# A change to a kernel

A Trainium2 kernel in raw Bass. Each change is traced through the code before it is run; then its result is given, and at the end why.

## The inputs

From the reference program:

~~~python
D_MODEL = 1024
BATCH = 1
SEQ = 512
DEPTH = 2
N_A = DEPTH // 2
N_B = DEPTH - N_A
POOL_WINDOWS = (2, 4, 8, 16)
N_POOL_GROUPS = len(POOL_WINDOWS)
GROUP_CH = D_MODEL // N_POOL_GROUPS
HEAD_DIM = 64
N_Q_HEADS = D_MODEL // HEAD_DIM
N_KV_HEADS = 4
Q_PER_KV = N_Q_HEADS // N_KV_HEADS
WINDOW = 128
BLOCK = 128
ROPE_THETA = 10000.0
ATTN_SCALE = 1.0 / math.sqrt(HEAD_DIM)
NEG_INF = -1e30
D_FF = 2816
CONV_WIDTH = 3
RMS_EPS = 1e-6
N_MIXERS = 2
N_A_LAYERS = (DEPTH + 1) // 2
N_B_LAYERS = DEPTH // 2
NORM_EPS = 1e-5
D_FF_2 = 4 * D_MODEL
N_MOD = 6
S5_WIDTH = D_MODEL
S5_GROUP = 16
S5_GROUPS = S5_WIDTH // S5_GROUP
S5_STATE = 64
S5_CHUNK = 128
S5_DT_MIN = 0.001
S5_DT_MAX = 0.1
M2_D_INNER = 2 * D_MODEL
M2_HEADDIM = 64
M2_HEADS = M2_D_INNER // M2_HEADDIM
M2_GROUPS = 4
M2_HPG = M2_HEADS // M2_GROUPS
M2_STATE = 128
M2_CONV = 4
M2_CHUNK = 128
M2_CONV_DIM = M2_D_INNER + 2 * M2_GROUPS * M2_STATE
M2_IN_DIM = M2_D_INNER + M2_CONV_DIM + M2_HEADS
M2_DT_MIN = 0.001
def setup_inputs(seed=0):
    out = dict(first_inputs(seed))
    for name, value in second_inputs(seed + 1).items():
        if name != "x":
            out[name + "_2"] = value
    return out
def setup_inputs(seed=0):
    import zlib
    import numpy as np
    out = dict(_drawn_inputs(seed))
    spreads = {}
    factors = {'ffn_conv_b': 3.481,
     'norm_mix_g_2': 5.718,
     'norm_mlp_g_2': 3.869,
     's5_lambda_re_2': 64.0,
     's5_lambda_im_2': 64.0,
     's5_log_dt_2': 64.0,
     's5_b_re_2': 64.0,
     's5_b_im_2': 64.0,
     's5_c_re_2': 64.0,
     's5_c_im_2': 64.0,
     's5_b_glu_2': 8.0,
     'm2_conv_b_2': 43.194,
     'm2_d_2': 52.16,
     'm2_norm_g_2': 25.917}
    for name, (base, spread) in spreads.items():
        noise = np.random.default_rng([zlib.crc32(name.encode()), seed]).standard_normal(out[name].shape)
        drawn = base * np.exp(spread * noise) if base else spread * noise
        out[name] = jnp.asarray(drawn.astype(out[name].dtype))
    for name, factor in factors.items():
        out[name] = (out[name] * factor).astype(out[name].dtype)
    return out
~~~

## The kernel

This version passes the check below. Parts that the changes do not touch are left out, as marked.

~~~python
from contextlib import ExitStack, contextmanager
import numpy as np
import concourse.bass as bass
from concourse import mybir
P = 128
T = 512
D = 1024
DC = D // P
FF = 2816
FC = FF // P
FH = FC // 2
MC = 4 * D // P
# ... lines 13 to 68 left out
Q5 = 4
# ... lines 70 to 76 left out
POOL_SET = {name: k + 1 for k, name in enumerate(("ones", "planes", "s5", "rows180", "rows181"))}
# ... lines 78 to 86 left out
def norm_adds_table():
    table, n = [], 0
# ... lines 89 to 94 left out
H_AT = {"ffn0": 0, "kv": 16, "q": 32, "ffn1": 40, "s5_in": 56, "s5_glu": 72, "mlp0": 80, "m2": 96, "mlp1": 112}
# ... lines 96 to 98 left out
    def after(self, k=1):
        self.n += k
        return self.now()
# ... lines 102 to 116 left out
def build(nc, weights, ada, c_row, vecs, consts, x_in, x_rows, pos_in, s5_b, s5_c, out):
    f32, f32r, i32 = mybir.dt.float32, mybir.dt.float32r, mybir.dt.int32
    ALU, ACT, AX = mybir.AluOpType, mybir.ActivationFunctionType, mybir.AxisListType
    ADD, SUB, MUL, MAX = ALU.add, ALU.subtract, ALU.mult, ALU.max
    at = [16512]
    def place(name, cols, dt=f32, offset=None):
        if offset is None:
            offset, at[0] = at[0], at[0] + (cols * 4 + 31) // 32 * 32
        return nc.alloc_sbuf_tensor_at(name, [P, cols], dt, offset=offset)
    KB = 1024
    H0 = at[0]
    h_hi, h_lo = place("h_hi", DC * T, f32r), place("h_lo", DC * T, f32r)
    A0 = at[0]
# ... lines 130 to 136 left out
    tg, tv, gl = place("tg", 2 * T), place("tv", 2 * T), place("gl", 2 * T)
    sq, sqsum, rstd = place("sq", 2 * T), place("sqsum", T), place("rstd", T)
# ... lines 139 to 141 left out
    ident, perm, ones = place("ident", P), place("perm", P), place("ones", P)
    at[0] = (at[0] + 31) // 32 * 32
    W0 = at[0]
# ... lines 145 to 154 left out
    dd_hi, dd_lo = place("pool_d_hi", DC * T, f32r, offset=H0 + 14 * KB), place("pool_d_lo", DC * T, f32r, offset=A0 + 40 * KB)
    cosT, sinT = rstd, place("sin", T, offset=A0 + 54 * KB)
    kdup = place("kdup", 4 * (P + T), offset=A0 + 20 * KB)
    posi = place("posi", T, i32, offset=A0 + 28 * KB)
    v_tok = place("v_tok", (NB + 1) * 256, offset=A0 + 48 * KB)
    s_sb = place("s_sb", 2 * 1024, offset=A0)
    p_t = place("p_t", 2 * 1024, offset=A0 + 8 * KB)
    masks = place("masks", 4 * P, offset=A0 + 30 * KB)
    mx = place("mx", 6 * 8, offset=W0 + 5 * KB)
    band_r, unit_r = place("band_r", 2 * P, f32r, offset=W0 + 4 * KB), place("unit_r", P, f32r, offset=A0 + 53 * KB)
    q = f
    small = place("small", 32 * 32, offset=W0)
    b_c, c_c = place("s5_b", D, offset=A0 + 12 * KB), place("s5_c", D, offset=A0 + 16 * KB)
    plane5 = [[place(f"plane{u}{k}", D, offset=A0 + (32 + 8 * u + 4 * k) * KB) for k in range(2)] for u in range(2)]
    prod5 = [place("prod5", D, offset=A0), place("prod5_next", D, offset=A0 + 56 * KB)]
    cross5 = [place("cross5", D, offset=A0 + 8 * KB), place("cross5_next", D, offset=A0 + 60 * KB)]
    PLANE_PIECES = [(n, piece) for n in (1, 2, 3, 4) for piece in range(4)]
    def prod_of(n):
        return prod5[min(n, 1)]
    b_again = place("b_again", D, offset=A0 + 28 * KB)
    bt_re = place("bt_re", D, offset=S0 + 16 * KB)
    bt_im = [place("bt_im0", T, offset=A0 + 22 * KB), place("bt_im1", T, offset=A0 + 54 * KB)]
# ... lines 177 to 186 stand in the diff
    par_dram = nc.dram_tensor("par5_dram", (DC * P, PAR5), f32, kind="Internal").ap()
    tab_dram = nc.dram_tensor("tab5_dram", (DC * P, D), f32, kind="Internal").ap()
    xbc = place("xbc", XC * T, offset=A0 + 32 * KB)
    dt_v, dt_e, dt_l, dt_w, dt_z, acs_row, dt_row = (place(f"dt{k}", T, offset=A0 + 2 * k * KB)[0:32, :] for k in range(7))
    acs_part = [place(f"acs_part{k}", T, f32r, offset=A0 + (14 + 2 * k) * KB)[0:32, :] for k in range(2)]
    y_tok, y_scaled = place("y_tok", T, offset=S0), place("y_scaled", T, offset=S0 + 2 * KB)
    y_off, z_gate = place("y_off", T, offset=S0 + 4 * KB), place("z_gate", T, offset=S0 + 6 * KB)
    xdt, x_skip = place("xdt", T, offset=S0 + 8 * KB), place("x_skip", T, offset=S0 + 10 * KB)
    acs_t, dt_t, decay, ea_t = (place(f"tok{k}", P, offset=S0 + 12 * KB + 512 * k) for k in range(4))
    prev, xdtd = place("prev", T, offset=S0 + 14 * KB), place("xdtd", T, offset=S0 + 16 * KB)
# ... lines 197 to 199 left out
    lmat = [place("lmat", 2 * T, offset=A0 + 24 * KB), place("lmat_far", 2 * T, offset=F0)]
    rows18 = [place("rows18", 2 * T, f32r, offset=A0 + 28 * KB), place("rows18_far", 2 * T, f32r, offset=F0 + 8 * KB)]
    cdec, causal = place("cdec", P, offset=W0), place("causal", P, offset=W0 + 512)
    cols18 = [place(f"cols18{k}", P, f32r, offset=W0 + 2 * KB + 512 * k) for k in range(2)]
    one_col, y_ss, y_std = (place(n, 1, offset=W0 + 3 * KB + 32 * k) for k, n in enumerate(("one_col", "y_ss", "y_std")))
    small32 = place("a_exp_col", 1, offset=W0 + 3 * KB + 96)[0:32, :]
# ... lines 206 to 225 left out
    ps = nc.psum_tensor("ps", [P, 8 * T], f32).__enter__()
    def bank(b, cols=T, p0=0, p1=P, off=0):
        return ps[p0:p1, b * T + off:b * T + off + cols]
# ... lines 229 to 263 left out
    def v(name, col=0, p=P):
        a, n = VECS[name]
        if isinstance(col, int):
            assert col < n
            return vec[0:p, a + col:a + col + 1]
        return vec[0:p, bass.ds(col + a, 1)]
    def vs(name, lo, hi, p=P):
        a, _ = VECS[name]
        return vec[0:p, a + lo:a + hi]
    def chunk(t, c, n=1):
        return t[:, c * T:(c + n) * T] if isinstance(c, int) else t[:, bass.ds(c * T, n * T)]
    def as3(ap, a):
        return ap.rearrange("p (a b) -> p a b", a=a)
    sems = {}
    def sem(name):
        if name not in sems:
            sems[name] = nc.semaphore(name).__enter__()
        return sems[name]
# ... lines 282 to 296 left out
    x_ready, dve_step = sem("x_ready"), sem("dve_step")
# ... lines 298 to 309 left out
    def _(sp):
        tokens = lambda b: sp.dma_start(x_tok[:, b * D:(b + 1) * D], x_rows[b * P:(b + 1) * P, :]).then_inc(sem(f"tok_landed{b}"), 16)
        gains = VECS["kv_norm"][0]
        sp.dma_start(band[:, :], consts[:, BAND:BAND + 4 * BW + 64]).then_inc(sem("band_landed"), 16)
# ... lines 314 to 316 left out
        def load(width):
            u = g.n % 2
            src = weights[bass.ds(g.now() * P, P), 0:width]
            sp.dma_start(raw[:, u * TILE:u * TILE + width], src).then_inc(raw_landed[u], 16)
            g.after()
        def next_load(width):
            sp.wait_ge(w_split, g.parts(2))
            load(width)
        def par_load(j):
            if j >= 4:
                sp.wait_ge(sem("y5_done"), j - 3)
# ... lines 328 to 335 stand in the diff
                sp.wait_ge(tile_done, tile_at(FIRST["s5_in"] - 1))
                sp.wait_ge(sem("plane_stored0"), 32 * 3)
                sp.wait_ge(sem("plane_stored1"), 32 * 2)
                sp.wait_ge(sem("bt_stored"), 48 * 4)
                for k in range(4):
                    sp.wait_ge(sem(f"tab_stored{k}"), 32)
                for j in range(3):
                    par_load(j)
                    tab_load(j)
# ... lines 345 to 366 left out
            for _ in range(tiles - 2 * pairs):
                if g.n >= 2:
                    sp.wait_ge(w_split, g.parts(2))
                load(width)
            if name == "pool":
                sp.dma_start(vec[:, 0:gains], vecs[:, 0:gains]).then_inc(sem("ident_landed"), 16)
                sp.dma_start(ident[:, :], consts[:, 0:P]).then_inc(sem("ident_landed"), 16)
                load(TILE)
                sp.dma_start(x[:, :], x_in).then_inc(sem("vec_landed"), 16)
                sp.dma_start(vec[:, gains:], vecs[:, gains:]).then_inc(sem("vec_landed"), 16)
                sp.dma_start(posi[:, :], pos_in).then_inc(sem("tables_landed"), 16)
                sp.dma_start(perm[:, :], consts[:, P:2 * P]).then_inc(sem("tables_landed"), 16)
                sp.dma_start(masks[:, :], consts[:, 2 * P + 64:UPPER]).then_inc(sem("tables_landed"), 16)
        for h in range(2):
            for c in range(0, DC, 2):
                sp.wait_ge(sem("y_ready"), h * DC + c + 2)
                sp.dma_start(as3(out[:, c * T:(c + 2) * T], 2)[:, :, h * TH:(h + 1) * TH],
                             as3(chunk(x, c, 2), 2)[:, :, h * TH:(h + 1) * TH]).then_inc(sem("y_stored"), 16)
        sp.wait_ge(sem("y_stored"), 16 * DC)
    @block.tensor
    def _(pe):
# ... lines 388 to 411 left out
        def half_tile(t, h, banks, k_chunks, outs, hi, lo, ready, at, by_k, rest=None):
# ... lines 413 to 447 left out
        def in_pair(names, outs, hi, lo, base, at, banks=None, late=None):
            before = starts(names[0])
            for h in range(2):
                for t in range(2):
                    u, e = (g.n + t) % 2, EMPTY[names[t]]
                    if h == 0:
                        pe.wait_ge(w_split, 2 * (g.n + t + 1))
                        if t and before:
                            pe.wait_ge(acc_free[before], freed[before][names[0]])
                        if e:
                            pe.wait_ge(acc_free[e], fr[e].now(1))
                            fr[e].after()
                    last = half_tile(t, h, banks[t] if banks else (2 * u, 2 * u + 1), DC, outs[t], hi, lo, (h_ready, base + h * DC), at, True)
                    if h:
                        last.then_inc(tile_done, 1)
            g.after(2)
        def phase(name, k_chunks, outs, hi, lo, ready, base, then=None, first=0, last=0):
# ... lines 465 to 524 left out
        SECOND = {(1, 0, 6): sum_of[1], (0, 1, 0): spread_of[1]}
# ... lines 526 to 554 left out
        pe.wait_ge(sem("pool_set"), POOL_SET["ones"])
# ... lines 556 to 606 left out
        def key_block(h, k):
            hi, lo = KV_IN[h]
            o = (g.n % 2) * TILE
            pe.wait_ge(h_ready, H_AT["kv"] + h * DC + k + 1)
# ... lines 611 to 656 left out
        def scores(j):
# ... lines 658 to 673 left out
            for hh in range(4):
                h = 4 * gkv + hh
                p0, c0, k0 = 64 * (h % 2), (h // 2) * T + n * P, gkv * (P + T) + n * P
# ... lines 677 to 680 left out
        def query_part(t, m, at={}):
# ... lines 682 to 685 left out
            for k in range(DC):
                if k in at:
                    at[k]()
                if t == m == 0:
                    pe.wait_ge(h_ready, H_AT["q"] + k + 1)
# ... lines 691 to 783 left out
        def feature5(m):
            u = g.n % 2
            pe.wait_ge(w_split, 2 * g.n + m % 2 + 1)
            pe.wait_ge(sem("u_ready"), m - 3 if m < 6 else m - 1)
            for k in range(DC):
                last = products(bank(m % 2), u * TILE + ((m % 2) * DC + k) * P, chunk(h_hi, k), chunk(h_lo, k), k == 0, k == DC - 1)
            if m % 2 == 0:
                last.then_inc(sem("even_done"), 1)
            else:
                last.then_inc(tile_done, 1)
                g.after()
        def inputs5(j):
            b = par5[j % 4]
            pe.wait_ge(sem(f"par_landed{j % 4}"), 16 * (j // 4 + 1))
            pe.wait_ge(sem("u_ready"), j + 1)
            if j:
                pe.wait_ge(sem("rot_in"), j)
            for part in range(2):
                for r in range(Q5):
                    for i in range(4):
                        rows, o = slice(32 * i, 32 * i + 32), (Q5 - 1 - r) * 2 * P + part * P
                        last = nc.tensor.matmul(bank(4 + i, P, off=part * P), b[rows, o:o + P], f[rows, j * T + r * P:j * T + (r + 1) * P],
                                                start=(r == 0), stop=(r == Q5 - 1))
            last.then_inc(sem("v_psum"), 1)
        def kernels5(j):
# ... lines 809 to 824 stand in the diff
                                 f[:, j * T:(j + 1) * T - lag * P], start=(lag == 0), stop=False)
            pe.wait_ge(sem("t_re"), j + 1)
            pe.wait_ge(sem("t_im"), j + 1)
            for r in range(Q5):
                for part in range(2):
# ... lines 830 to 846 stand in the diff
                kernels5(j + 2)
        pe.wait_ge(sem("y5_read"), DC - 1)
        phase("s5_glu", DC, 2, h_hi, h_lo, h_ready, H_AT["s5_glu"], last=2)
        out_pair("s5_glu", DC, 2, h_hi, h_lo, SINGLE_OUT)
        def mlp(layer):
            ab = 4 * FH + 2 * MH * layer
            hb, name = H_AT[f"mlp{layer}"], f"mlp{layer}_in_a"
            in_pair((name, name), (2, 2), h_hi, h_lo, hb, SINGLE_IN)
            phase(name, DC, 2, h_hi, h_lo, h_ready, hb, first=2)
            phase(f"mlp{layer}_out_a", MH, 1, a_hi, a_lo, a_ready, ab)
            phase(f"mlp{layer}_in_b", DC, 2, h_hi, h_lo, h_ready, hb)
# ... lines 858 to 860 left out
        in_pair(("m2_dt", "m2_bc"), (1, 2), h_hi, h_lo, H_AT["m2"], {(0, 0, 6): sum_of[1], (1, 0, 3): spread_of[1]})
        pe.wait_ge(sem("m2_act"), M2_STEP["dt_copied"])
        phase("m2_bc", DC, 2, h_hi, h_lo, h_ready, H_AT["m2"], first=1)
        def rows_turned(s):
# ... lines 865 to 867 left out
            for k_, row in enumerate((acs_row, dt_row)):
                for c in range(NB):
                    last = nc.tensor.transpose(bank(6, 32, off=k_ * P + c * 32), row[:, c * P:(c + 1) * P], ident[0:32, 0:32])
# ... lines 871 to 999 left out
    def _(act):
# ... lines 1001 to 1038 left out
        def square(src, dst, **scaled):
            if C["sq"].n > 1:
                act.wait_ge(sq_added, C["sq"].now(1))
# ... lines 1042 to 1057 left out
        def split_halves(h, chunks, dst, shift=None):
            for c in chunks:
# ... lines 1060 to 1062 left out
                nc.scalar.activation(halved(dst, c, h), tg[:, s * TH:(s + 1) * TH], ACT.Identity, bias=0.0 if shift is None else shift(c)).then_inc(h_hi_done, 1)
# ... lines 1064 to 1086 left out
        def stream_squares(h, *chunks):
            for c in chunks:
                if h or c >= 4:
                    act.wait_ge(sem("start_pe"), START_STEP[f"k{h}_sum{c - 4}" if c >= 4 else f"k0_sum{c + 4}"])
                nc.scalar.activation(tg[:, c % 4 * TH:(c % 4 + 1) * TH], halved(x, c, h), ACT.Square).then_inc(sem("start_act"), 1)
# ... lines 1092 to 1148 left out
        def split_norm(dst, shift=None, at=None):
            for c in range(DC):
# ... lines 1151 to 1154 left out
                nc.scalar.activation(chunk(dst, c), chunk(tg, c % 2), ACT.Identity, bias=b).then_inc(h_hi_done, 1)
# ... lines 1156 to 1160 left out
        act.wait_ge(sem("pool_set"), POOL_SET["ones"])
# ... lines 1162 to 1228 left out
        nc.scalar.activation(sv(0), vs("log_dt", 0, 32), ACT.Exp).then_inc(sem("s5_dt"), 1)
# ... lines 1230 to 1237 left out
        def rope_sines(s):
            if s == 5:
                act.wait_ge(sem("angles"), 1)
                nc.scalar.activation(cosT[:, :], sinT[:, :], ACT.Sin, scale=0.5).then_inc(sem("half_sin"), 1)
                nc.scalar.activation(chunk(tv, 1), sinT[:, :], ACT.Sin).then_inc(sem("full_sin"), 1)
        def ffn(layer):
            wcol, bcol = 3 * 2 * FC * layer, 2 * FC * layer
            hidden = Count()
            def conv_glu(u):
# ... lines 1247 to 1253 left out
                nc.scalar.activation(chunk(gl, u), chunk(tg, u), ACT.Gelu_apprx_tanh).then_inc(gelu_done, 1)
# ... lines 1255 to 1272 left out
            def transposed5(s):
# ... lines 1274 to 1280 left out
                nc.scalar.activation(bt_re[:, :], ps[:, 6 * T:8 * T], ACT.Copy).then_inc(sem("b5_copied"), 1)
# ... lines 1282 to 1291 left out
            def tables5(s):
                for j in ((0, 1), (2, 3), (4,), (5,), (6,), (7,))[s]:
                    t = table5[j % 4]
                    cos, sin = t[:, 0:T], t[:, T:2 * T]
                    act.wait_ge(sem("turns"), j + 1)
                    nc.scalar.activation(cos, sin, ACT.Sin, scale=3.1415925).then_inc(sem("half5"), 1)
                    nc.scalar.activation(sin, sin, ACT.Sin, scale=6.283185)
                    act.wait_ge(sem("half5"), j + 1)
                    nc.scalar.activation(cos, cos, ACT.Square).then_inc(sem("square5"), 1)
                    act.wait_ge(sem("square5"), j + 1)
                    nc.scalar.activation(cos, cos, ACT.Identity, scale=-2.0, bias=1.0).then_inc(sem("table5"), 1)
# ... lines 1303 to 1344 left out
        act.wait_ge(sem("pool_set"), POOL_SET["planes"])
# ... lines 1346 to 1359 left out
        def query_raw(t, m):
# ... lines 1361 to 1366 left out
            nc.scalar.activation(chunk(tg, m), bank(6 + m), ACT.Copy).then_inc(qraw, 1)
        def copy_weights(j):
# ... lines 1369 to 1375 left out
            nc.scalar.activation(p_t[:, (j % 2) * 1024 + lo:(j % 2) * 1024 + 1024], ps[:, b0 * T + lo:(b0 + 2) * T], ACT.Copy).then_inc(sem("pt_copied"), 1)
# ... lines 1377 to 1468 left out
        def feature5(m):
            if m % 2 == 0 and m >= 4:
                act.wait_ge(sem("even_done"), EVEN5 + m // 2 - 1)
            else:
                act.wait_ge(tile_done, tile_at(g.n))
            if m % 2:
                g.after()
            nc.scalar.activation(by_token(chunk(f, m)), in_order(bank(m if m < 4 else m % 2)), ACT.Copy).then_inc(sem("u_ready"), 1)
        def kernels5(j):
# ... lines 1478 to 1480 left out
            for i in range(4):
                rows = slice(32 * i, 32 * i + 32)
                nc.scalar.activation(as3(k5[j % 2], Q5)[rows, :, rows], as3(bank(2 + (j + 1) % 2, P, 32 * i, 32 * i + 32), Q5),
                                     ACT.Copy).then_inc(sem("k5_copied"), 1)
# ... lines 1485 to 1490 left out
        act.wait_ge(sem("pool_set"), POOL_SET["s5"])
# ... lines 1492 to 1518 left out
        def glu(u):
            j = oc.now()
            nc.scalar.activation(chunk(tg, u), bank(2 * u), ACT.Identity, bias=v("b_glu", j)).then_inc(sem("glu_pre"), 1)
            nc.scalar.activation(chunk(tv, u), bank(2 * u + 1), ACT.Sigmoid, bias=v("b_glu", j + DC)).then_inc(sem("glu_pre"), 1)
# ... lines 1523 to 1527 left out
        def gate_half(t, h):
# ... lines 1529 to 1534 left out
            nc.scalar.activation(halved(tv, u, h), bank(2 * u + 1, TH, off=h * TH), ACT.Sigmoid, bias=v("b_glu", j + DC)).then_inc(sem("glu_pre"), 1)
# ... lines 1536 to 1540 left out
        def mlp(layer):
            ar = Count(4 * FH + 2 * MH * layer)
            rsq = Count(2 * MH * layer)
            def relu(u):
                act.wait_ge(a_ready, ar.now(2))
                nc.scalar.activation(chunk(tg, u), bank(2 * u), ACT.Relu)
                nc.scalar.activation(chunk(tv, u), bank(2 * u + 1), ACT.Relu).then_inc(acc_free["act"], 1)
# ... lines 1548 to 1566 left out
                    tiles(f"mlp{layer}_out_b", squares, (oc, 1), (xw, 1), (C["sq"], 1), splits="last", last=2)
# ... lines 1568 to 1585 left out
        def conv_silu(u):
# ... lines 1587 to 1592 left out
            nc.scalar.activation(chunk(xbc, xc.now()), chunk(tg, u), ACT.Silu).then_inc(sem("xbc_done"), 1)
            act.wait_ge(acc_free["dve"], fd.after())
            nc.scalar.activation(chunk(xbc, xc.now() + 1), chunk(tv, u), ACT.Silu).then_inc(sem("xbc_done"), 1)
# ... lines 1596 to 1692 left out
    def _(dve):
        g, split = Count(), Count()
        C = {k: Count() for k in ("norm", "spread", "hp", "half", "step", "hi", "lo", "conv", "a_hi", "x", "qraw", "ada", "landed")}
        def mark(ins):
            ins.then_inc(dve_step, 1)
            return C["step"].after()
        def split_lo(parts=(0, 1)):
            if 0 in parts:
                if split.n >= total:
                    return
                split.after()
            u = (split.n - 1) % 2
            for part in parts:
                dve.wait_ge(w_hi_done, split.parts(1 - part))
                o = slice(u * TILE + part * TILE // 2, u * TILE + (part + 1) * TILE // 2)
                nc.vector.tensor_tensor(w_lo[:, o], raw[:, o], w_hi[:, o].bitcast(f32), SUB).then_inc(w_split, 1)
        def ada_product():
            dve.wait_ge(ada_landed, C["landed"].after(16))
            dve.wait_ge(sem("mod_kept"), C["ada"].now() + 1)
            for m in range(2):
                w = ada_w[:, m * D:(m + 1) * D]
                ins = nc.vector.scalar_tensor_tensor(w, w, 1.0, cond[:, :], MUL, MUL, accum_out=mod_at[:, m:m + 1])
# ... lines 1715 to 1751 left out
        def norm_half(h, gains, dst_hi, dst_lo, shift=None, between={}):
# ... lines 1753 to 1755 left out
            for c in range(DC + 2):
# ... lines 1757 to 1760 left out
                if c >= 2:
                    dve.wait_ge(h_hi_done, C["hi"].after())
                    dst, hi = halved(dst_lo, c - 2, h), halved(dst_hi, c - 2, h).bitcast(f32)
                    if shift is None:
                        ins = nc.vector.tensor_tensor(dst, tmp(c - 2), hi, SUB)
                    else:
                        ins = nc.vector.scalar_tensor_tensor(dst, tmp(c - 2), shift(c - 2), hi, ADD, SUB)
# ... lines 1768 to 1772 left out
        def post_halves(h, chunks, gains, src=None, ready=None, rstd_all=None):
            steps = []
            for i in range(len(chunks) + 1):
# ... lines 1776 to 1780 left out
                if i:
                    xc = halved(x, chunks[i - 1], h)
                    dve.wait_ge(dve_step, steps[i - 1])
# ... lines 1784 to 1810 left out
        def low_part(dst, src, gain_col, hi):
            dve.wait_ge(h_hi_done, C["hi"].after())
            C["lo"].after()
            nc.vector.scalar_tensor_tensor(dst, src, gain_col, hi.bitcast(f32), MUL, SUB).then_inc(h_ready, 1)
        def stream_halves(h, post, between):
            steps = []
            for i in range(DC + 2):
# ... lines 1818 to 1820 left out
                if 1 <= i <= DC:
                    xc = halved(x, i - 1, h)
                    dve.wait_ge(dve_step, steps[i - 1])
# ... lines 1824 to 1858 left out
        def norm_x(gains, dst_hi, dst_lo, shift=None, halves=False, at=None):
            two = lambda ap: as3(ap, 2) if halves else ap
            rs = as3(bank(NORM, 3 * T), 2)[:, :, 0:TH] if halves else bank(NORM)
            def lo(c):
# ... lines 1863 to 1865 left out
                if shift is None:
                    ins = nc.vector.tensor_tensor(*args, chunk(dst_hi, c).bitcast(f32), SUB)
                else:
                    ins = nc.vector.scalar_tensor_tensor(*args, shift(c), chunk(dst_hi, c).bitcast(f32), ADD, SUB)
# ... lines 1870 to 1879 left out
        def post_norm(gain_name, col):
            norm_rstd()
            steps = []
            for c in range(DC + 1):
# ... lines 1884 to 1886 left out
                if c:
                    dve.wait_ge(dve_step, steps[c - 1])
                    nc.vector.tensor_tensor(chunk(x, c - 1), chunk(x, c - 1), chunk(f, c - 1), ADD).then_inc(x_ready, 1)
        dve.wait_ge(sem("band_landed"), 16)
        for b in range(NB):
            dve.wait_ge(sem("start_act"), START_STEP[f"std{b}"])
            dve.wait_ge(dve_step, mark(nc.vector.reciprocal(rcol[:, b:b + 1], rcol[:, b:b + 1])))
            ins = nc.vector.tensor_scalar(band_tok[b][:, :], band[:, 0:4 * BW], rcol[:, b:b + 1], None, MUL)
            if b == 0:
                dve.wait_ge(dve_step, mark(ins))
                ins = nc.vector.tensor_scalar(as3(band_tok[0][:, :], 4)[:, :, 0:16], as3(band[:, 4 * BW:], 4), rcol[:, 0:1], None, MUL)
            ins.then_inc(sem("start_dve"), 1)
        def pool_w_lo(grp):
# ... lines 1900 to 1905 left out
            ins = nc.vector.tensor_tensor(w_lo[:, o], raw[:, o], w_hi[:, o].bitcast(f32), SUB)
# ... lines 1907 to 1911 left out
        for c in range(DC):
            dve.wait_ge(sem("pool_dhi"), c + 1)
            nc.vector.scalar_tensor_tensor(chunk(dd_lo, c), bank(c), v("mix_pre", c), chunk(dd_hi, c).bitcast(f32), MUL, SUB).then_inc(pool_d, 1)
        g.after()
        dve.wait_ge(dve_step, at_gain)
# ... lines 1917 to 1939 left out
        def chain(ins):
            dve.wait_ge(dve_step, mark(ins))
# ... lines 1942 to 1988 left out
        RE, NIM = S5_ROWS["lam_re"], S5_ROWS["lam_nim"]
        CR, CI = S5_ROWS["coef_re"], S5_ROWS["coef_im"]
# ... lines 1991 to 2037 left out
        def complex5(n, raw, p_row, q_row, ops, prod, cross, re_done, planes, part=None):
            wide = lambda row: sv(row).rearrange("p (a o) -> p a o", o=1).broadcast_to([P, 32, 16])
            re, im = as3(raw[:, 0:T], 32), as3(raw[:, T:2 * T], 32)
            p_, q_ = wide(p_row), wide(q_row)
            if part in (None, 0):
# ... lines 2043 to 2045 left out
                nc.vector.tensor_tensor(as3(prod[:, T:2 * T], 32), im, q_, MUL).then_inc(sem("prod5"), 1)
# ... lines 2047 to 2051 left out
            if part in (None, 2):
                planes()
                for half in range(2):
                    rows, cols = slice(64 * half, 64 * half + 64), slice(16 * half, 16 * half + 16)
                    ins = nc.vector.tensor_tensor(as3(plane_of(n)[1], 32)[rows, :, cols], as3(cross[:, 0:T], 32)[rows],
# ... lines 2057 to 2061 left out
        def early5(n, piece):
            raw, rows, ops = (b_c, (CR[0], CI[0]), (SUB, ADD)) if n == 0 else (c_c, (RE[n - 1], NIM[n - 1]), (ADD, SUB))
            p_, q_ = (sv(row).rearrange("p (a o) -> p a o", o=1).broadcast_to([P, 32, 16]) for row in rows)
            re, im = as3(raw[:, 0:T], 32), as3(raw[:, T:2 * T], 32)
            prod, cross = prod_of(n), cross5[min(n, 1)]
            def add_blocks(dst, src, op, made):
                dve.wait_ge(sem("pool_set"), POOL_SET["planes"])
                if n >= 2:
                    dve.wait_ge(sem(f"plane_stored{n % 2}"), 32 * (n // 2))
                for half in range(2):
                    rows, cols = slice(64 * half, 64 * half + 64), slice(16 * half, 16 * half + 16)
                    ins = nc.vector.tensor_tensor(as3(dst, 32)[rows, :, cols], as3(src[:, 0:T], 32)[rows], as3(src[:, T:2 * T], 32)[rows], op)
                ins.then_inc(made, 1)
            if piece == 0:
                nc.vector.tensor_tensor(as3(prod[:, 0:T], 32), re, p_, MUL)
                nc.vector.tensor_tensor(as3(prod[:, T:2 * T], 32), im, q_, MUL).then_inc(sem("prod5"), 1)
# ... lines 2078 to 2083 left out
            else:
                dve.wait_ge(dve_step, cross_made[n])
# ... lines 2086 to 2092 left out
        def turns5(j):
            t = table5[j % 4]
            cos, sin = t[:, 0:T], t[:, T:2 * T]
# ... lines 2096 to 2101 left out
            nc.vector.tensor_tensor(sin, sin, cos, SUB).then_inc(sem("turns"), 1)
# ... lines 2103 to 2116 left out
        def ffn(layer):
            wcol = 3 * 2 * FC * layer
            hidden = Count()
            def conv_glu(u):
                j = hidden.now()
                for s in (1, 2):
                    for m, t in ((0, tg), (1, tv)):
                        if s == 1:
                            dve.wait_ge(conv_pre, C["conv"].after())
                        else:
                            dve.wait_ge(dve_step, C["step"].now(1 - m))
                        ins = nc.vector.scalar_tensor_tensor(
# ... lines 2129 to 2136 left out
                nc.vector.tensor_tensor(chunk(a_lo, slot.now()), chunk(gl, u), chunk(a_hi, slot.now()).bitcast(f32),
                                        SUB).then_inc(a_ready, 1)
# ... lines 2139 to 2148 left out
            for half in "ab":
# ... lines 2150 to 2152 left out
                if half == "a":
                    if layer == 0:
                        angles5()
                    else:
                        dve.wait_ge(a_ready, 2 * FH * layer + FH)
                        chain(nc.vector.memset(gl[:, :], 0.0))
                        nc.vector.memset(sq[:, :], 0.0).then_inc(sem("late_zero"), 1)
# ... lines 2160 to 2171 left out
                    tiles(f"ffn{layer}_out_b", add_out, (out_chunk, 1), splits="last", then=more_turns5 if layer else constants5, last=2)
# ... lines 2173 to 2177 left out
            if layer:
                second_norm(add_half, post, lambda c: gain[:, c:c + 1], h_hi, h_lo, lambda c: mod[:, c:c + 1], (sem("tab_stored2"), sem("tab_stored3")))
# ... lines 2180 to 2197 left out
        nc.vector.scalar_tensor_tensor(sinT[:, :], chunk(tv, 1), v("rope_sign"), bank(NORM), MUL, MUL).then_inc(sem("angles"), 1)
        dve.wait_ge(sem("angles"), 2)
        def rope(b, m, src, dst):
# ... lines 2201 to 2205 left out
            nc.vector.tensor_tensor(dst, chunk(tv, m), chunk(gl, m), ADD).then_inc(sem("rope_done"), 1)
# ... lines 2207 to 2235 left out
        def output_lo(j):
            dve.wait_ge(sem("o_hi"), {HELD: HELD, HELD + 1: HELD + 1}.get(j, j + HELD + 2 if j < HELD else j + HELD) + 1)
            src = held(j) if j < HELD else as3(bank(output_bank(j), 256), 2)
            nc.vector.tensor_tensor(head_block(h_lo, j), src, head_block(h_hi, j).bitcast(f32), SUB).then_inc(sem("o_split"), 1)
# ... lines 2240 to 2277 left out
        split_lo()
        post_halves(0, (6, 7), post)
        rstd_of(0)
        split_lo()
        rstd_on_all()
        norm_half(0, pre, h_hi, h_lo, None, {6: split_lo})
        rstd_of(1)
        split_lo()
        rstd_on_all()
        post_halves(1, range(DC), post)
        rstd_of(1)
        rstd_on_all()
        norm_half(1, pre, h_hi, h_lo)
        g.after(6)
        dve.wait_ge(sem("plane_stored0"), 32 * 3)
        dve.wait_ge(sem("plane_stored1"), 32 * 2)
        dve.wait_ge(sem("cond_ready"), 2)
        ffn(1)
        def next_tile():
# ... lines 2297 to 2366 stand in the diff
            dve.wait_ge(sem("glu_pre"), gp_.after(2))
            chain(nc.vector.tensor_tensor(chunk(tg, u), chunk(tg, u), chunk(tv, u), MUL))
            xx = chunk(x, oc.now())
            nc.vector.scalar_tensor_tensor(xx, chunk(tg, u), mod[:, bass.ds(oc.now() + 16, 1)], xx, MUL, ADD).then_inc(acc_free["dve"], 1)
            oc.after()
        modulation(0, 32, "norm_mlp")
        tiles("s5_glu", glu, (oc, 1), (gp_, 2), (C["step"], 1), splits="last", last=2)
        def glu_half(t, h):
            free, u = evacuated(t, h)
            dve.wait_ge(sem("glu_pre"), gp_.after(2))
            chain(nc.vector.tensor_tensor(halved(gl, u, h), halved(gl, u, h), halved(tv, u, h), MUL))
# ... lines 2378 to 2380 left out
        def mlp(layer):
            fa = Count(freed["act"][f"mlp{layer}_in_a"])
            def squared(u):
                dve.wait_ge(acc_free["act"], fa.after())
                for t in (tg, tv):
                    nc.vector.tensor_tensor(chunk(t, u), chunk(t, u), chunk(t, u), MUL).then_inc(sem("relu_sq"), 1)
                for t in (tg, tv):
                    dve.wait_ge(a_hi_done, C["a_hi"].after())
                    nc.vector.tensor_tensor(chunk(a_lo, hc.now()), chunk(t, u), chunk(a_hi, hc.now()).bitcast(f32), SUB).then_inc(a_ready, 1)
# ... lines 2390 to 2433 left out
        def conv4(u):
            for s in (1, 2, 3):
                for m, t in ((0, tg), (1, tv)):
                    if s == 1:
                        dve.wait_ge(conv_pre, C["conv"].after())
                    else:
                        dve.wait_ge(dve_step, C["step"].now(0 if s == 3 and m else 1))
                    ins = nc.vector.scalar_tensor_tensor(
# ... lines 2442 to 2473 left out
        def decay_parts(s):
            if s == 0:
                dve.wait_ge(sem("m2_act"), M2_STEP["acs_hi_done"])
                nc.vector.tensor_tensor(acs_part[1], acs_row, acs_part[0].bitcast(f32), SUB).then_inc(sem("m2_dve"), 1)
            elif s == 2:
                dve.wait_ge(sem("m2_act"), M2_STEP["rows_copied"])
                dve.wait_ge(sem("m2_pe"), M2_STEP["alast_done"])
                nc.vector.scalar_tensor_tensor(decay[:, :], bank(7, P), float(D), acs_t[:, :], MUL, SUB).then_inc(sem("m2_dve"), 1)
# ... lines 2482 to 2568 left out
    def _(gp):
# ... lines 2570 to 2584 left out
        def add_chunks(n, then=None):
# ... lines 2586 to 2598 left out
        def second_adds(f_first, then=None):
# ... lines 2600 to 2625 left out
        gp.memset(zero_r[:, :].bitcast(f32), 0.0).then_inc(sem("pool_set"), 1)
# ... lines 2627 to 2634 left out
        def real5(n, prod, plane, op):
            gp.wait_ge(sem("prod5"), n + 1)
            for half in range(2):
                rows, cols = slice(64 * half, 64 * half + 64), slice(16 * half, 16 * half + 16)
                ins = gp.tensor_tensor(as3(plane[:, :], 32)[rows, :, cols], as3(prod[:, 0:T], 32)[rows], as3(prod[:, T:2 * T], 32)[rows], op)
            ins.then_inc(sem("plane_re"), 1)
        def ffn(layer):
            def product(s, load):
# ... lines 2643 to 2645 left out
                gp.tensor_tensor(chunk(gl, u), chunk(gl, u), chunk(tv, u), MUL).then_inc(prod_done, 1)
# ... lines 2647 to 2678 left out
        ins.then_inc(sem("pool_set"), 1)
        gp.wait_ge(sem("pool_set"), POOL_SET["planes"])
# ... lines 2681 to 2690 left out
        for part in range(2):
# ... lines 2692 to 2697 left out
        zero(C["norm"].after(), slice(0, TH))
        add_halves(0, *range(DC))
        add_halves(1, 4, 5)
        C["norm"].after()
        add_halves(1, 6, 7, 0, 1, 2, 3)
        zero(C["norm"].after(), slice(TH, T))
        add_halves(1, *range(DC))
        C["norm"].after()
        ffn(1)
        gp.wait_ge(sem("tab_stored1"), 32)
        gp.wait_ge(norm_sum_done, C["norm"].n)
        gp.memset(gl[:, :], 0.0)
# ... lines 2710 to 2715 stand in the diff
        def rows_zeroed(k):
            gp.memset(rows18[k][:, :].bitcast(f32), 0.0).then_inc(sem("pool_set"), 1)
            gp.wait_ge(sem("pool_set"), POOL_SET[f"rows18{k}"])
        gp.wait_ge(h_ready, H_AT["m2"] + 2 * DC)
        for k in range(2):
            gp.memset(cols18[k][:, :].bitcast(f32), 0.0)
        rows_zeroed(0)
        gp.dma_start(causal[:, :], consts[:, UPPER:UPPER + P]).then_inc(sem("causal_landed"), 16)
        for k in range(2):
            gp.dma_start(cols18[k][0:2, :], consts[0:2, ONE_ROWS:ONE_ROWS + P].bitcast(f32r)).then_inc(sem("const18"), 16)
# ... lines 2726 to 2744 left out
        def carry(i):
            gp.wait_ge(dve_step, off_scaled[i])
            gp.wait_ge(sem("xdt_done"), i + 1)
            gp.tensor_tensor(y_off[:, :], y_off[:, :], x_skip[:, :], ADD).then_inc(sem("m2_pool"), 1)
        def y_low(i):
            gp.wait_ge(sem("y_hi"), i + 1)
            gp.tensor_tensor(y_block(a_lo, i), as3(y_scaled[:, :], 4), y_block(a_hi, i).bitcast(f32), SUB).then_inc(sem("y_lo"), 1)
# ... lines 2752 to 2793 left out
    at = [0]
# ... lines 2795 to 2897 left out
    ins = arrays(inputs)
# ... lines 2899 to 2905 left out
~~~

## The check

Each version is built for the chip and then run in the instruction-level simulator with its race detector on. The run must end, and the outputs must be finite and agree with the reference within bounds. A version can fail by a data race, a semaphore race, a deadlock, NaN or inf, wrong values, a read of memory that it has not written, or a refusal by the build. The simulator fills memory that was never written with NaN and refuses most reads of bytes that still belong to an earlier tile.

## Change 1, to the kernel above

~~~diff
--- before.py
+++ after.py
@@ -177,10 +177,9 @@
     table5 = [place("table5", D, offset=A0 + 24 * KB), gl, tg, tv]
     par5 = [place(f"par5{k}", PAR5, offset=A0 + 9 * k * KB) for k in range(4)]
     tab5 = [place(f"tab5{k}", D, offset=A0 + (36 + 4 * k) * KB) for k in range(3)]
-    v5 = [[place(f"v5_{k}{part}", T, offset=A0 + (48 + 6 * part + 2 * k) * KB) for part in range(2)] for k in range(3)]
-    x5 = [tv[:, 0:T], tv[:, T:2 * T]]
-    t5 = [[place("t5_re", T, offset=A0 + 60 * KB)[:, :], place("t5_im", T, offset=A0 + 62 * KB)[:, :]], [sq[:, 0:T], sq[:, T:2 * T]]]
-    p5 = [tg[:, 0:T], tg[:, T:2 * T]]
+    v5 = [place(f"v5_{k}", 2 * T, offset=A0 + (48 + 4 * k) * KB) for k in range(3)]
+    t5 = [place("t5", 2 * T, offset=A0 + 60 * KB), sq]
+    skip = place("skip5", 32 * DC, offset=W0 + 4 * KB)
     k5 = [gl[:, 0:T], gl[:, T:2 * T]]
     decay5 = [sqsum, rstd]
     PLANES5 = 10
@@ -328,8 +327,7 @@
             sp.dma_start(par5[j % 4][:, :], par_dram[j * P:(j + 1) * P, :]).then_inc(sem(f"par_landed{j % 4}"), 16)
         def tab_load(j):
             if j >= 3:
-                sp.wait_ge(sem("t_re"), j - 2)
-                sp.wait_ge(sem("t_im"), j - 2)
+                sp.wait_ge(sem("turned_out"), j - 2)
             sp.dma_start(tab5[j % 3][:, :], tab_dram[j * P:(j + 1) * P, :]).then_inc(sem(f"tab_landed{j % 3}"), 16)
         for name, tiles, width, _ in PHASES:
             if name == "s5_glu":
@@ -809,16 +807,21 @@
             b = par5[j % 4]
             if j >= 3:
                 pe.wait_ge(sem("y5_read"), j - 2)
+            if j == 0:
+                pe.wait_ge(sem("skip_set"), 1)
             for part in range(2):
                 for i in range(4):
                     o = B0_AT + part * P + 32 * i
                     c4 = as3(b[:, C_AT:B0_AT], Q5)[:, :, part * P + 32 * i:part * P + 32 * i + 32]
                     last = nc.tensor.matmul(as3(bank(2 + (j + 1) % 2, P, 32 * i, 32 * i + 32), Q5), b[:, o:o + 32], c4,
-                                            start=(part == 0), stop=(part == 1))
+                                            start=(part == 0), stop=False)
+            for i in range(4):
+                rows = slice(32 * i, 32 * i + 32)
+                last = nc.tensor.matmul(bank(2 + (j + 1) % 2, 32, 32 * i, 32 * i + 32), skip[rows, 32 * j:32 * j + 32], ident[rows, rows],
+                                        start=False, stop=True)
             last.then_inc(sem("k_psum"), 1)
         def outputs5(j):
             b, yb = par5[j % 4], 2 + j % 2
-            pe.wait_ge(sem("k_ready"), j + 1)
             pe.wait_ge(sem("k5_copied"), 4 * min(j + 2, DC))
             for lag in range(Q5):
                 nc.tensor.matmul(bank(yb, T - lag * P, off=lag * P), k5[j % 2][:, lag * P:(lag + 1) * P],
@@ -830,17 +833,17 @@
                     for i in range(4):
                         o = C_AT + r * 2 * P + part * P + 32 * i
                         last = nc.tensor.matmul(bank(yb, P - 1, 32 * i, 32 * i + 32, off=r * P + 1), b[:, o:o + 32],
-                                                t5[j % 2][part][:, i * P:(i + 1) * P - 1], start=False, stop=(r == Q5 - 1 and part == 1))
+                                                t5[j % 2][:, part * T + i * P:part * T + (i + 1) * P - 1], start=False, stop=(r == Q5 - 1 and part == 1))
             last.then_inc(sem("y5_done"), 1)
-        in_pair(("s5_in", "s5_in"), (2, 2), h_hi, h_lo, H_AT["s5_in"], {**SECOND, (1, 1, 2): lambda: inputs5(0)}, banks=((0, 1), (2, 3)))
+        in_pair(("s5_in", "s5_in"), (2, 2), h_hi, h_lo, H_AT["s5_in"], {**SECOND, (1, 1, 2): lambda: inputs5(0), (1, 1, 6): lambda: inputs5(1)}, banks=((0, 1), (2, 3)))
+        feature5(4)
         pe.wait_ge(sem("u_ready"), 4)
         kernels5(0)
-        inputs5(1)
         kernels5(1)
         for j in range(DC):
             if j + 2 < DC:
                 inputs5(j + 2)
-            if j + 4 < DC:
+            if 5 <= j + 4 < DC:
                 feature5(j + 4)
             outputs5(j)
             if j + 2 < DC:
@@ -2297,70 +2300,76 @@
             split_lo()
             g.after()
         table = lambda j: tab5[j % 3]
-        def rotate_in(j):
+        def blocks4(t):
+            return t[:, :].rearrange("p (h i c) -> p h i c", h=2, i=4)
+        def on_both(t):
+            return t.rearrange("p (h i c) -> p h i c", h=1, i=4).broadcast_to([P, 2, 4, P])
+        def turn_in(j):
             v, cos, sin = v5[j % 3], table(j)[:, 0:T], table(j)[:, T:2 * T]
-            re, im = (ps[:, 4 * T:8 * T].rearrange("p (i c) -> p i c", i=4)[:, :, part * P:(part + 1) * P] for part in range(2))
+            both = ps[:, 4 * T:8 * T].rearrange("p (i b) -> p i b", i=4)[:, :, 0:2 * P].rearrange("p i (h c) -> p h i c", h=2)
             dve.wait_ge(sem(f"tab_landed{j % 3}"), 16 * (j // 3 + 1))
             dve.wait_ge(sem("v_psum"), j + 1)
             if j:
                 dve.wait_ge(sem("v_ready"), 2 * j)
             if j >= 3:
-                dve.wait_ge(sem("t_re"), j - 2)
-                dve.wait_ge(sem("t_im"), j - 2)
-            nc.vector.tensor_tensor(as3(v[0][:, :], 4), as3(cos, 4), re, MUL)
-            nc.vector.tensor_tensor(as3(x5[0], 4), as3(sin, 4), im, MUL).then_inc(sem("rot_re"), 1)
-            nc.vector.tensor_tensor(as3(v[1][:, :], 4), as3(cos, 4), im, MUL)
-            nc.vector.tensor_tensor(as3(x5[1], 4), as3(sin, 4), re, MUL).then_inc(sem("rot_in"), 1)
-            dve.wait_ge(sem("rot_re"), j + 1)
-            nc.vector.tensor_tensor(v[0][:, :], v[0][:, :], x5[0], ADD).then_inc(sem("v_ready"), 1)
+                dve.wait_ge(sem("turned_out"), j - 2)
+            nc.vector.tensor_tensor(blocks4(v), on_both(cos), both, MUL)
+            nc.vector.tensor_tensor(blocks4(tv), on_both(sin), both, MUL).then_inc(sem("rot_in"), 1)
+        def join_in(j):
+            v = v5[j % 3]
             dve.wait_ge(sem("rot_in"), j + 1)
-            nc.vector.tensor_tensor(v[1][:, :], v[1][:, :], x5[1], SUB).then_inc(sem("v_ready"), 1)
-        def skip5(j):
-            k0 = k5[j % 2][:, 0:P]
-            dve.wait_ge(sem("k5_copied"), 4 * (j + 1))
-            nc.vector.scalar_tensor_tensor(k0, ident[:, :], v("s5_d", j), k0, MUL, ADD).then_inc(sem("k_ready"), 1)
+            nc.vector.tensor_tensor(v[:, 0:T], v[:, 0:T], tv[:, T:2 * T], ADD).then_inc(sem("v_ready"), 1)
+            nc.vector.tensor_tensor(v[:, T:2 * T], v[:, T:2 * T], tv[:, 0:T], SUB).then_inc(sem("v_ready"), 1)
         def scan(j):
             dve.wait_ge(sem("decay_set"), j + 1)
             for part in range(2):
-                v = v5[j % 3][part][:, :]
+                v = v5[j % 3][:, part * T:(part + 1) * T]
                 dve.wait_ge(sem("v_ready"), 2 * j + part + 1)
                 nc.vector.tensor_tensor_scan(v, decay5[j % 2][:, :], v, 0.0, MUL, ADD).then_inc(sem("scanned"), 1)
-        def rotate_out(j):
-            re, im = t5[j % 2]
-            cos, sin, v = table(j)[:, 0:T], table(j)[:, T:2 * T], v5[j % 3]
+        def turn_out(j):
+            t, v, cos, sin = t5[j % 2], v5[j % 3], table(j)[:, 0:T], table(j)[:, T:2 * T]
             if j:
                 dve.wait_ge(sem("t_re"), j)
                 dve.wait_ge(sem("t_im"), j)
             if j >= 2:
                 dve.wait_ge(sem("y5_done"), j - 1)
             dve.wait_ge(sem("scanned"), 2 * j + 2)
-            nc.vector.tensor_tensor(re, cos, v[0][:, :], MUL)
-            re_parts = mark(nc.vector.tensor_tensor(p5[0], sin, v[1][:, :], MUL))
-            nc.vector.tensor_tensor(im, sin, v[0][:, :], MUL)
-            nc.vector.tensor_tensor(p5[1], cos, v[1][:, :], MUL).then_inc(sem("t_parts"), 1)
-            dve.wait_ge(dve_step, re_parts)
-            nc.vector.tensor_tensor(re, re, p5[0], SUB).then_inc(sem("t_re"), 1)
-            dve.wait_ge(sem("t_parts"), j + 1)
-            nc.vector.tensor_tensor(im, im, p5[1], ADD).then_inc(sem("t_im"), 1)
+            nc.vector.tensor_tensor(blocks4(t), on_both(cos), blocks4(v), MUL)
+            nc.vector.tensor_tensor(blocks4(tg), on_both(sin), blocks4(v), MUL).then_inc(sem("turned_out"), 1)
+        def join_out(j):
+            t = t5[j % 2]
+            dve.wait_ge(sem("turned_out"), j + 1)
+            nc.vector.tensor_tensor(t[:, 0:T], t[:, 0:T], tg[:, T:2 * T], SUB).then_inc(sem("t_re"), 1)
+            nc.vector.tensor_tensor(t[:, T:2 * T], t[:, T:2 * T], tg[:, 0:T], ADD).then_inc(sem("t_im"), 1)
         def lo5(j):
             dve.wait_ge(h_hi_done, C["hi"].after())
             C["lo"].after()
             nc.vector.tensor_tensor(chunk(h_lo, j), chunk(f, j), chunk(h_hi, j).bitcast(f32), SUB).then_inc(h_ready, 1)
-        rotate_in(0)
-        next_tile()
+        turn_in(0)
+        split_lo((0,))
+        join_in(0)
+        split_lo((1,))
+        g.after()
+        turn_in(1)
+        scan(0)
+        join_in(1)
+        turn_out(0)
         for j in range(DC):
             if j + 1 < DC:
-                rotate_in(j + 1)
-            skip5(j)
-            scan(j)
-            rotate_out(j)
-            if j in (1, 3, 5):
+                scan(j + 1)
+            join_out(j)
+            if j in (1, 3):
                 next_tile()
-            if j == 6:
-                lo5(0)
-                lo5(1)
-                lo5(2)
-        for j in range(3, DC):
+            if j + 2 < DC:
+                turn_in(j + 2)
+            if j + 1 < DC:
+                turn_out(j + 1)
+            if j + 2 < DC:
+                join_in(j + 2)
+        for j in range(4):
+            lo5(j)
+        next_tile()
+        for j in range(4, DC):
             lo5(j)
         oc, gp_ = Count(), Count()
         def glu(u):
@@ -2710,6 +2719,13 @@
         for t in decay5:
             ins = gp.memset(as3(t[:, :], 4)[:, :, 0:1], 0.0)
         ins.then_inc(sem("pool_set"), 1)
+        gp.wait_ge(sem("pool_set"), POOL_SET["s5"])
+        for i in range(4):
+            rows = slice(32 * i, 32 * i + 32)
+            unit = ident[rows, rows].rearrange("p (j b) -> p j b", j=1).broadcast_to([32, DC, 32])
+            weight = vs("s5_d", 0, DC)[rows].rearrange("p (j b) -> p j b", b=1).broadcast_to([32, DC, 32])
+            ins = gp.tensor_tensor(as3(skip[rows, :], DC), unit, weight, MUL)
+        ins.then_inc(sem("skip_set"), 1)
         gp.wait_ge(sem("scanned"), 2 * DC)
         single_adds()
         single_adds()
~~~

### Trace

1. Diff, hunk by hunk.
 - Layout: `v5` becomes three 4 KiB tiles, `t5` one 4 KiB tile plus `sq`. `x5` and `p5` go, and `skip` is placed at `W0 + 4 * KB`.
 - `tab_load`: waits on `turned_out`.
 - PE `kernels5`: waits `skip_set` and adds four 32x32 matmuls. `outputs5` loses `k_ready`.
 - PE order: `inputs5(1)` moves into `in_pair`, and `feature5(4)` moves before the kernels.
 - DVE: four-dimensional operands, turn/join split, new software pipeline, moved `next_tile` and `lo5`.
 - Pool: builds `skip` from `ident` and `s5_d`.

2. Space. `v5[k]` covers A0+48..52, 52..56 and 56..60 KiB; `t5[0]` covers 60..64. The old tiles covered exactly 48..60 and 60..64. `skip` is 32*8*4 = 1024 bytes, W0+4..5 KiB. `small` ends at W0+4 and `mx` starts at W0+5. `band_r` has the same bytes; its uses are left out, though its name belongs to the band work. No printed S5 tile overlaps `skip`.

3. Operand shapes. `both` is [P, h=2 step 128, i=4 step 512, c=128], three free dimensions, starting at bank 4. `on_both(cos)` has step 0 over h. Does this fit a DVE operand? The Trainium skill (DVE scalar operands) names the `tensor_tensor` layout as three 3-D patterns. The partition count sits outside the step/count pairs, so three free dimensions fit. Only one input is PSUM, and the output is SBUF.

4. Arithmetic. `turn_in`: v = (cos·re, cos·im), tv = (sin·re, sin·im). `join_in`: v0 += tv[T:2T] gives cos·re + sin·im; v1 -= tv[0:T] gives cos·im − sin·re. Both match the removed lines. `turn_out` and `join_out`: t0 = cos·v0 − sin·v1, t1 = cos·v1 + sin·v0, also matching.

5. Same-engine hazards. `join_in(j)` waits `rot_in` j+1, and `turn_in(j)` waits `v_ready` 2j before rewriting `tv`. For j=1 that is 2, set by both joins of 0. `scan` part 0 waits 2j+1 and part 1 waits 2j+2. `turn_out(j)` waits `scanned` 2j+2 and `t_re`, `t_im` at j before rewriting `tg`. `join_out(j)` waits `turned_out` j+1. `v5[0]` is reused by `turn_in(3)`, which waits `turned_out` 1. `t5[0]` is reused by `turn_out(2)`, which waits `y5_done` 1, so the PE has read it. These close.

6. Table slots. `tab_load(3)` overwrites slot 0 after `turned_out` 1. `turn_out(0)` is the last reader of table 0, and `turn_in(0)` precedes it on the same queue. `tab_load(7)` waits 5, hence `turn_out(4)`, the reader of slot 1. Closed.

7. Pipeline trips. Prologue: turn_in 0, join_in 0, turn_in 1, scan 0, join_in 1, turn_out 0. Trip 0: scan 1, join_out 0, turn_in 2, turn_out 1, join_in 2. `turn_in(2)` needs `v_psum` 3; the PE in its trip 0 runs `inputs5(2)`, waiting `rot_in` 2 (already set) and `u_ready` 3. Trip 3: `turn_in(5)` needs `inputs5(5)` with `u_ready` 6, and `feature5(5)` was issued in PE trip 1. `tab_load(5)` needs `turned_out` 3 from DVE trip 1, and `par_load(5)` needs `y5_done` 2, whose `join_out(1)` is in trip 1. Trip 7: scan and turns are skipped, `join_out(7)` runs. Everything is produced exactly eight times.

8. Does `scan(j+1)` before `join_out(j)` close a cycle? It needs `decay_set` j+2 before `y5_done` can reach j+1. `decay5` has two slots, which permits one step ahead. The ACT lines that fill it are left out, so the order is not printed; no cycle is shown.

9. Early `inputs5(1)` at (1,1,6): `u_ready` 2 needs features 0 and 1, from tile 0, whose `tile_done` follows h=1, t=0. `rot_in` 1 needs `turn_in(0)`, which waits `v_psum` 1 from (1,1,2) and the table. DVE has no wait on tile 1 before that. Banks 4..7 are rewritten only after `rot_in` 1, while the pair accumulates in 2 and 3. Closed.

10. Early `feature5(4)`: writes bank 0 after `u_ready` 1, the read of feature 0. It needs `w_split` 2g+1, given by `split_lo((0,))` right after `turn_in(0)`; the old code blocked DVE on the same tile there. Its high half comes from ACT lines left out. Trips 1, 2 and 3 give features 5, 6, 7; feature 6 needs the tile split in DVE trip 1. Tiles split: one in the prologue, trips 1 and 3, one at the end, four as before.

11. Late last split: `lo5(0..3)` wait only `h_hi_done`. The SP interleaving of glu tiles with `tab_load(6)` and `tab_load(7)` is left out, so nothing printed ties those loads to the delayed split.

12. Skip term. Pool writes skip[r, 32j+b] = ident·s5_d[r, j] in each 32-row block, all SBUF, all 128 partitions covered. The matmul out[m,n] = Σ skip[k,32j+m]·ident[k,n] is the diagonal of d. It lands in columns 0..31 of quadrant i, which is lag 0 of `as3(bank, Q5)`; ACT copies that to `k5[rows, 0, rows]`. The old `k0 + ident·s5_d` is the same value.

13. Accumulation flags. The part 0 matmul in quadrant i clears that quadrant and sets its 128 columns; part 1 adds, and the skip matmul without `start` adds on set bits. `stop` covers only 32 columns; the PSUM page says last_mm has no effect, and `outputs5` likewise stops on a subset. Four row tiles write one bank: could they collide? The PSUM page's measured error is for one bank × quadrant, and here each row tile i writes only quadrant i. AWS's own sentence is bank-wide, a remaining doubt.

14. Synchronisation of `skip`: Pool increments `skip_set` after its fourth op, PE waits 1 at j=0. Pool reads `ident` and `vec`, landed at the start; Pool has waited on `norm_sum_done`, late PE work, though the exact chain to those loads is left out. Pool's own wait `POOL_SET["s5"]` follows its memset. With `k_ready` gone, `outputs5` waits `k5_copied` 4·(j+2), covering all four copies of j; nobody else rewrites `k5` until ACT.

15. `mark` removed from `rotate_out` shifts `dve_step` by eight, but the later users take the count from `C["step"]` or recorded values.

16. Forecast: no certain fault appears. The riskiest new access is the `turn_in` rewrite of `tv` and banks 4..7, closed by `v_ready` 2j and `rot_in`. The remaining doubts are a deadlock through unprinted ACT or SP order and the row tiles sharing a bank. A pass is the likelier result.

Verdict before the run: it passes the check (chance of passing: 77 in 100).

### Result

The version passed the check. It also gave the right result on a Trainium2 chip.

## Why change 1 passed

A near version failed with a data race:

~~~text
RaceCondition: Serialization hazard (Pool instruction with Q7 core 2 writing SBUF partitions 32-47 then Pool instruction with Q7 core 0 writing SBUF partitions 32-47): the earlier instruction is Pool instruction #214 and engine Pool is only synchronized with Pool instructions through #211 when the current instruction issues; two Q7 cores both reading, or both writing, the same 16 SBUF partitions at the same time can corrupt data and hang the Pool engine (seen on trn2 hardware). Make the Pool engine wait for the earlier instruction's completion before it issues the current one.
Earlier instruction:
[cut]
~~~

From that version to this one:

~~~diff
--- before.py
+++ after.py
@@ -2720,4 +2720,5 @@
             ins = gp.memset(as3(t[:, :], 4)[:, :, 0:1], 0.0)
         ins.then_inc(sem("pool_set"), 1)
+        gp.wait_ge(sem("pool_set"), POOL_SET["s5"])
         for i in range(4):
             rows = slice(32 * i, 32 * i + 32)
~~~

The easiest place to break is Pool's hand-over from the `decay5` memsets to the build of `skip`. The memsets run `for t in decay5` over `t[:, :]`, start partition 0, so Q7 core 2 writes partitions 32-47. The new `gp.tensor_tensor` writes `skip[rows, :]` with `rows = slice(32 * i, 32 * i + 32)`. At i=1 the operand starts at partition 32, so core 0 writes 32-47. The buffers differ, but the hazard is two cores on the same 16 partitions.

Pool program order does not close this. The GPSIMD skill page says a completion does not hold back the next Pool instruction. The message supplies the deciding rule: two cores writing the same 16 partitions at once can corrupt data and hang the engine.

The memsets end in `ins.then_inc(sem("pool_set"), 1)`, and `gp.wait_ge(sem("pool_set"), POOL_SET["s5"])` makes Pool wait before the loop. The near version lacks only that line, and its message names core 2 then core 0 on 32-47, synchronized through #211 while the earlier instruction is #214. That #214 is one of these memsets is likely; the message as printed does not show it.

The four new operations write disjoint rows, so they do not repeat the conflict. `pe.wait_ge(sem("skip_set"), 1)` then orders the PE read.

The trace in hindsight. The forecast held, but the trace passed over the main risk. Step 14 mentions that "Pool's own wait `POOL_SET["s5"]` follows its memset" without saying why it is needed, and no step counts Q7 cores from a start partition. Step 16 names "the `turn_in` rewrite of `tv` and banks 4..7" as riskiest; the near run shows the exposed place was Pool. No step's arithmetic is false.

The result settles the doubts in step 13 (row tiles sharing a bank) and in steps 8 and 11 (orders through unprinted ACT and SP lines) for this kernel; the chip gave the right result too. Steps 8, 10, 11 and 14 rested partly on left-out lines, and so did the `band_r` use in step 2.

To carry over. When a change adds Pool compute on operands starting at a partition other than 0 after Pool work starting at 0, count the Q7 cores from each start and look for a completion wait between them, even where the buffers differ.
